# A change to a kernel

A Trainium2 kernel in raw Bass. Each change is traced through the code before it is run; then its result is given, and at the end why.

## The inputs

From the reference program:

~~~python
D_MODEL = 1024
BATCH = 1
SEQ = 512
DEPTH = 2
DEC_BATCH = 1
DEC_SEQ = 64
PAST_LEN = 1024
CHUNK = 64
HEAD_DIM = 64
A_HEADS = 4
A_WIDTH = A_HEADS * HEAD_DIM
A_BAND_CHUNKS = 8
A_WINDOW = A_BAND_CHUNKS * CHUNK
REL_MAX = 128
REL_SIZE = REL_MAX + CHUNK
B_HEADS = 8
B_WIDTH = B_HEADS * HEAD_DIM
Q_BLOCK = 128
C_GROUPS = 4
C_GROUP_W = 64
C_WIDTH = C_GROUPS * C_GROUP_W
C_CHUNK = 128
N_BRANCH = 3
P_TOTAL = 3 * A_WIDTH + 3 * B_WIDTH + B_HEADS + 2 * C_WIDTH + N_BRANCH * D_MODEL
D_FF = 2752
FFN_RES = 0.5
N_MOD = 9
RMS_EPS = 1e-6
NEG_INF = -1e30
FORGET_BIAS_INIT = 3.0
kernel_name = "hybrid_streaming_encoder_step"
_drawn_inputs = setup_inputs
def setup_inputs(seed: int = 0) -> dict:
    key = jax.random.key(seed)
    ks = jax.random.split(key, 26)
    def nrm(k, shape, s=1.0):
        return jax.random.normal(k, shape, jnp.float32) * s
    a_rows = min(A_WINDOW, PAST_LEN)
    return {
        "x_prompt": nrm(ks[0], (BATCH, SEQ, D_MODEL)),
        "x_sample": nrm(ks[1], (DEC_BATCH, DEC_SEQ, D_MODEL)),
        "c_prompt": nrm(ks[2], (BATCH, D_MODEL)),
        "c_sample": nrm(ks[3], (DEC_BATCH, D_MODEL)),
        "cache_a_k": nrm(ks[4], (DEPTH, DEC_BATCH, a_rows, A_HEADS, HEAD_DIM)),
        "cache_a_v": nrm(ks[5], (DEPTH, DEC_BATCH, a_rows, A_HEADS, HEAD_DIM)),
        "cache_b_k": nrm(ks[6], (DEPTH, DEC_BATCH, PAST_LEN, B_HEADS, HEAD_DIM)),
        "cache_b_v": nrm(ks[7], (DEPTH, DEC_BATCH, PAST_LEN, B_HEADS, HEAD_DIM)),
        "cache_b_logf": jax.nn.log_sigmoid(FORGET_BIAS_INIT + nrm(ks[8], (DEPTH, DEC_BATCH, PAST_LEN, B_HEADS))),
        "w_ada": nrm(ks[9], (DEPTH, D_MODEL, N_MOD * D_MODEL), 0.5 * D_MODEL ** -0.5),
        "b_ada": nrm(ks[10], (DEPTH, N_MOD * D_MODEL), 0.02),
        "norm_g": 1.0 + nrm(ks[11], (DEPTH, 6, D_MODEL), 0.01),
        "ffn_w1": nrm(ks[12], (DEPTH, 2, D_MODEL, 2 * D_FF), D_MODEL ** -0.5),
        "ffn_w2": nrm(ks[13], (DEPTH, 2, D_FF, D_MODEL), D_FF ** -0.5),
        "w_in": nrm(ks[14], (DEPTH, D_MODEL, P_TOTAL), D_MODEL ** -0.5),
        "b_forget": FORGET_BIAS_INIT + nrm(ks[15], (DEPTH, B_HEADS), 0.1),
        "b_gate": nrm(ks[16], (DEPTH, N_BRANCH * D_MODEL), 0.02),
        "a_rel_bias": nrm(ks[17], (DEPTH, A_HEADS, REL_SIZE), 0.5),
        "c_vnorm_g": 1.0 + nrm(ks[18], (DEPTH, C_WIDTH), 0.01),
        "c_spatial_w": nrm(ks[19], (DEPTH, C_GROUPS, C_CHUNK, C_CHUNK), C_CHUNK ** -0.5),
        "c_spatial_b": 1.0 + nrm(ks[20], (DEPTH, C_GROUPS, C_CHUNK), 0.1),
        "w_br_a": nrm(ks[21], (DEPTH, A_WIDTH, D_MODEL), A_WIDTH ** -0.5),
        "w_br_b": nrm(ks[22], (DEPTH, B_WIDTH, D_MODEL), B_WIDTH ** -0.5),
        "w_br_c": nrm(ks[23], (DEPTH, C_WIDTH, D_MODEL), C_WIDTH ** -0.5),
        "w_out": nrm(ks[24], (DEPTH, D_MODEL, D_MODEL), D_MODEL ** -0.5),
    }
def setup_inputs(seed=0):
    import zlib
    import numpy as np
    out = dict(_drawn_inputs(seed))
    spreads = {}
    factors = {'cache_b_logf': 46.388,
     'norm_g': 5.156,
     'b_gate': 8.0,
     'a_rel_bias': 3.011,
     'c_vnorm_g': 22.884,
     'cache_b_v': 3.444,
     'b_forget': 4.128}
    for name, (base, spread) in spreads.items():
        noise = np.random.default_rng([zlib.crc32(name.encode()), seed]).standard_normal(out[name].shape)
        drawn = base * np.exp(spread * noise) if base else spread * noise
        out[name] = jnp.asarray(drawn.astype(out[name].dtype))
    for name, factor in factors.items():
        out[name] = (out[name] * factor).astype(out[name].dtype)
    return out
~~~

## The kernel

This version passes the check below. Parts that the changes do not touch are left out, as marked.

~~~python
import numpy as np
import concourse.bass as bass
from concourse import mybir
F32 = mybir.dt.float32
F32R = mybir.dt.float32r
ACT = mybir.ActivationFunctionType
ALU = mybir.AluOpType
AXX = mybir.AxisListType.X
P = 128
D_MODEL = 1024
SEQ = 512
DEC = 64
TOK = SEQ + DEC
HALF = TOK // 2
DEPTH = 2
PAST = 1024
A_WIN = 512
HD = 64
A_HEADS, B_HEADS = 4, 8
CHUNK = 64
REL_MAX = 128
C_GROUPS = 4
D_FF = 2752
KD = D_MODEL // P
KF = -(-D_FF // P)
N_MOD = 9
N_ADA = N_MOD * KD
NT = 5
EPS = 1e-6
NEG = -1e30
FAR = 3e38
A_PAIRS, B_PAIRS = A_HEADS // 2, B_HEADS // 2
# ... lines 33 to 39 stand in the diff
EST, VAR, R1 = range(3)
SHIFT, TOTAL_P, INVERSE = range(3)
NCONST, NMASK = 2, 3
IDENT, ONES = range(NCONST)
TRI_GT, CAUSAL, TRI_LE = range(NMASK)
SH = 2
# ... lines 46 to 53 left out
TAIL = D_FF - (KF - 1) * P
# ... lines 55 to 64 left out
def running(counts):
    at, base = [0] * (len(counts[0]) - 1), {}
    for name, *n in counts:
        base[name] = tuple(at)
        at = [x + y for x, y in zip(at, n)]
    return base, tuple(at)
# ... lines 71 to 81 left out
def f2_count(l, ab, o):
    inside = [u for u in range(KD) if f2_tiles(u)[-1] % CHUNK_TILES != CHUNK_TILES - 1]
    return (2 * l + (ab == "b")) * len(inside) + sum(u <= o for u in inside)
# ... lines 85 to 94 left out
PIECES = (F2_PIECES, OUT_PIECES, F2_PIECES)
PIECE_AT = (0, len(F2_PIECES), len(F2_PIECES) + len(OUT_PIECES))
N_PIECES = sum(len(x) for x in PIECES)
# ... lines 98 to 101 left out
H_GROUPS = ((0, 1), (1, 2), (2, 4), (4, 6), (6, 8))
OUT_H = ((0, 4), (4, 6), (6, 8))
def pieces(j, b=None):
    want = BOTH if b is None else (b,)
    return [p for p, (_, halves) in enumerate(PIECES[j]) if halves == want]
# ... lines 107 to 112 left out
def columns(b):
    return slice(b * HALF, (b + 1) * HALF)
def moving(b):
    return columns(0) if b == 0 else slice(HALF, TOK + SH)
def spans(halves):
    all_spans = [(0, 0, slice(0, HALF)), (1, 0, slice(HALF, SEQ)), (1, 1, slice(SEQ, TOK))]
    return [s for s in all_spans if s[0] in halves]
# ... lines 120 to 123 left out
class Signal:
    def __init__(self, nc, name, per_layer, slots=0, step=1):
        self.sem = nc.alloc_semaphore(name)
        self.per_layer, self.slots, self.step = per_layer, slots, step
    def done(self, l, n):
        return (l * self.per_layer + n + 1) * self.step + self.slots
    def free(self, l, n):
# ... lines 131 to 136 stand in the diff
WORK = HEAD_WORK + (1, 1, 1, 1) * (TWINS - 1)
HEAD_UNITS = (0, 0, 0, 0, 1, 1, 1, 2)
def stage_work(st):
    n = STAGE_ENDS[st] - (STAGE_ENDS[st - 1] if st else LEAD)
    out = list(WORK)
    for at in (11, 19, 23, 15, 5, 3, 2, 22, 18, 14, 10, 7, 6):
        if sum(out) > n:
            out[at] -= 1
    assert sum(out) == n and min(out) >= 0, (st, n, out)
    return out
def taken_at(st, part):
    done, end = STAGE_ENDS[st - 1] if st else LEAD, st * TRI + (part + 1) * KD
    for step, n in enumerate(stage_work(st)):
        done += n
        if done >= end:
            at = step - len(HEAD_WORK)
            unit = HEAD_UNITS[step] if at < 0 else 2 + 2 * (at // 4) + (0, 1, 1, 2)[at % 4]
            return min(UNITS - 1, unit + (part == 1))
def unit_shape(u, cached):
    hh, i = UNIT[u]
    if i < 4:
        return hh, i, P, P * (i + 1), i + 1, [(0, P * (i + 1))]
# ... lines 159 to 172 stand in the diff
        n = int(np.prod(shape[1:])) * 4
        if at is None and n >= ALIGN * SLOTS:
            arena[0] = (arena[0] + ALIGN - 1) // ALIGN * ALIGN
        if at is None:
            at = arena[0]
            arena[0] += (n + 31) // 32 * 32
# ... lines 179 to 197 left out
    mask = sb("mask", [P, NMASK, P], at=ada_at)
# ... lines 199 to 201 left out
    const = sb("const", [P, NCONST, P])
# ... lines 203 to 211 left out
    row = sb("row", [P, 3, PROBS])
# ... lines 213 to 233 left out
    SC = PAST + DEC
    at = [att]
    def sa(name, shape, keep=True):
        t = sb(name, shape, at=at[0])
        if keep:
            at[0] += int(np.prod(shape[1:])) * 4
        return t
# ... lines 241 to 248 stand in the diff
    w_mix = sb("w_mix", [P, C_GROUPS, P], at=sp_at + NT * 1024)
    c_gain = sb("c_gain", [P, 256], at=sp_at + NT * 1024 + 2048)
    cache_k = sa("cache_k", [P, PAST])
    cache_v = sa("cache_v", [P, 8, P])
    q_st = sa("q_stage", [P, TOK])
    k_st = sa("k_stage", [P, TOK])
    v_st = sa("v_stage", [P, TOK])
    nxt = sa("next", [P, 3, TOK])
    v_tok = sa("v_tok", [P, NT, P])
    cache_f = sa("cache_f", [P, 8, B_HEADS])
    later_f = sa("later_f", [P, 8, B_HEADS])
    earlier_f = sa("earlier_f", [P, 4, B_HEADS])
    c_mix = sa("c_mix", [P, 2, TOK])
    logf = sa("logf", [P, NT, B_HEADS])
    b_forget = sa("b_forget", [P, B_HEADS])
    own_decay = sa("own_decay", [P, 2, P])
    b_gate = sa("b_gate", [P, 3, KD])
    assert at[0] <= nc.sbuf_usable_end
    ps = nc.alloc_psum_tensor("ps", [P, 8, 512], F32)
    pair = [ps[:, 2 * p:2 * p + 2, 0:HALF] for p in range(4)]
    sum_y = [ps[:, bank, 0:HALF] for bank in (4, 7)]
    def shifted(p):
        return ps[:, 2 * p + 1, HALF:HALF + SH]
    ada_ps = ps[:, 6, 0:ADA_COLS]
    ada_turn = ps[:, 7, 0:ADA_COLS]
    start_ps = ps[:, 5:7, 0:HALF]
    first_ps = ps[:, 7, 0:ADA_COLS]
    first_turn = [ps[:, 7, ADA_COLS:2 * ADA_COLS], ps[:, 1, 0:ADA_COLS]]
# ... lines 277 to 284 stand in the diff
    S = lambda *a, **k: Signal(nc, *a, **k)
    raw_full = [S(f"raw_full{s}", 0, step=16) for s in range(SLOTS)]
    hi_ready = S("hi_ready", 0)
    lo_ready = S("lo_ready", 0)
    chunk_done = S("chunk_done", 0)
    acc_free = [S(f"acc_free{s}", GROUP_N[s], 1) for s in (0, 1)]
    first_full = [S(f"first_full{s}", 0, step=16) for s in range(4)]
    first_used = S("first_used", 0)
    ada_full = [S(f"ada_full{s}", 0, step=16) for s in (0, 1)]
# ... lines 294 to 331 left out
    tail_in = S("tail_in", 2, step=32)
# ... lines 333 to 335 left out
    cond_in = S("cond_in", 0, step=16)
    h_in = S("h_in", 0, step=16)
    start_in = S("start_in", 0, step=16)
    small_in = S("small_in", 0, step=16)
    roll_out = S("roll_out", 2, step=16)
    mix_in = S("mix_in", 7, step=16)
# ... lines 342 to 352 left out
    vc_ready = S("vc_ready", 1)
    mixed = S("mixed", 1)
    mix_ready = S("mix_ready", 1)
    strip_in = S("strip_in", A_PAIRS, step=16)
    ck_in = S("ck_in", NP - 1, step=16)
# ... lines 358 to 364 stand in the diff
    k_staged = S("k_staged", NP)
    v_staged = S("v_staged", NP)
    v_turned = S("v_turned", NP)
    v_ready = S("v_ready", NP)
    scores_ready = S("scores_ready", NSEG)
    scores_taken = S("scores_taken", NSEG, 2)
    exp_ready = S("exp_ready", NP * UNITS)
    norm_ready = S("norm_ready", NP * UNITS)
    prob_turned = S("prob_turned", NP * UNITS, PROBS)
    prob_t_ready = S("prob_t_ready", NP * UNITS, 1)
    o_summed = S("o_summed", NP * TWINS, 1)
    o_high = S("o_high", NP * TWINS + 2)
    o_taken = S("o_taken", NP * TWINS + 2, 1)
    oc_made = S("oc_made", 2)
    branch_done = S("branch_done", 2 * KD)
    out_kv = S("out_kv", 2 * NP, step=16)
    kv_free = S("kv_free", NP, 1)
    out_small = S("out_small", 2, step=16)
    out_h = S("out_h", 0, step=16)
    def x_index(n, b, k):
        return (n * 2 + b) * KD + k
    def h_index(j, b, k):
        return (j * 2 + b) * len(H_GROUPS) + next(i for i, (k0, k1) in enumerate(H_GROUPS) if k0 <= k < k1)
    def shifts(l, n):
        at = (l * N_MOD + 3 * n) * KD
# ... lines 390 to 398 left out
    def _(sp):
        sp.dma_start(cond[:, :, :], ins["cond"]).then_inc(cond_in.sem, 16)
        sp.dma_start(h[:, :, :], ins["x"]).then_inc(h_in.sem, 16)
        for name, dst in (("const", const[:, :, :]), ("b_ada", ada_all[:, :, :])):
# ... lines 403 to 412 left out
        def mixer_inputs(l):
# ... lines 414 to 418 left out
            sp.dma_start(mask[:, :, :], ins["mask"]).then_inc(mix_in.sem, 16)
            sp.dma_start(b_gate[:, :, :].rearrange("p a b -> p (a b)"), row_of("b_gate", l)).then_inc(mix_in.sem, 16)
            sp.dma_start(cache_k[:, :], row_of("ck_b", l * B_PAIRS)).then_inc(first_ck_in.sem, 16)
            sp.dma_start(cache_v[:, :, :].rearrange("p t n -> p (t n)"), row_of("cv_b", l * B_PAIRS)
                         ).then_inc(first_cv_in.sem, 16)
        def load(l, ph, i, src, index):
# ... lines 425 to 427 left out
            sp.dma_start(w_in[:, c % SLOTS, :], src[index:index + 1, :, :].rearrange("a p n -> p (a n)")
# ... lines 429 to 434 left out
        for l in range(DEPTH):
# ... lines 436 to 439 left out
            for name, out in (("cache_a_k", "roll_k"), ("cache_a_v", "roll_v")):
                sp.dma_start(outs[out][l:l + 1, :, :], ins[name][l:l + 1, DEC:A_WIN, :]).then_inc(roll_out.sem, 16)
# ... lines 442 to 461 left out
        for b in BOTH:
            for k0, k1 in OUT_H:
                sp.wait_ge(h_ready.sem, h_ready.done(DEPTH - 1, h_index(2, b, k1 - 1)))
                sp.dma_start(outs["h"][:, k0:k1, columns(b)], h[:, k0:k1, columns(b)]).then_inc(out_h.sem, 16)
    @block.tensor
    def _(pe):
        credits(pe, [prob_turned, o_summed])
        mm, turn_in = nc.tensor.matmul, nc.tensor.transpose
        def split_tile(out, c, t, hi, lo, cols, first, last, halves=BOTH):
# ... lines 471 to 487 left out
        def pair_free(l, ph, p, i):
            pe.wait_ge(acc_free[p].sem, acc_free[p].free(l, GROUP_AT[ph][p] + i))
        def whole_chunk(l, ph, i, p, group, hi, lo, cols, gate=None):
# ... lines 491 to 500 left out
        def sum_of_y(l, j, b):
            pe.wait_ge(y_added.sem, y_added.done(l, last_piece(j, b)))
            mm(sum_y[b], const[:, ONES, :], acc_y[:, columns(b)], start=True, stop=True).then_inc(sum_y_ready.sem, 1)
        def bands_of_h(l, j, b, k0):
            pe.wait_ge(sq_h_ready.sem, sq_h_ready.done(l, x_index(j, b, k0 + BANDS - 1)))
# ... lines 506 to 515 left out
        def first_group(l, ph, n):
            j = (l, n - 1) if n else (l - 1, 2)
            first = (l, n) == (0, 0)
# ... lines 519 to 546 left out
        def start_squares():
            for k0 in (0, BANDS):
                pe.wait_ge(start_sq.sem, start_sq.done(0, k0 + BANDS - 1))
# ... lines 550 to 663 left out
        def project_ahead(l, j):
            if j < (NP - 1) * TRI:
                project_tile(l, 2 + j // TRI, j % TRI)
            elif j < (NP - 1) * TRI + 2 * KD:
# ... lines 668 to 695 left out
        def before_pairs(l):
# ... lines 697 to 701 left out
            for t in range(NT):
                m = P if t < 4 else DEC
                r = turn_in(ps[0:m, 4, t * 8:t * 8 + 8], nxt[0:8, 2, t * P:t * P + m], const[0:8, IDENT, 0:8])
# ... lines 705 to 707 left out
            for t in range(NT):
                m = P if t < 4 else DEC
                for c in (0, 1):
                    at = (t % 2) * 256 + c * P
                    r = turn_in(ps[0:m, 5 + t // 2, at:at + P], nxt[:, c, t * P:t * P + m], const[:, IDENT, :])
# ... lines 713 to 715 left out
            mm(ps[0:B_HEADS, 4, 128:128 + DEC], logf[0:DEC, 4, :], mask[0:DEC, TRI_LE, 0:DEC],
               start=True, stop=True)
            pe.wait_ge(vc_copied.sem, vc_copied.done(l, 0))
            for t in range(4):
                o = ps[0:B_HEADS, 7, t * P:(t + 1) * P]
                mm(o, logf[:, t, :], mask[:, TRI_LE, :], start=True, stop=t == 0)
                if t:
                    mm(o, earlier_f[:, t, :], const[:, ONES, :], start=False, stop=True)
            for t in range(8):
                o = ps[0:B_HEADS, 5 + t // 4, (t % 4) * P:(t % 4 + 1) * P]
                r = mm(o, cache_f[:, t, :], mask[:, TRI_GT, :], start=True, stop=t == 7)
                if t < 7:
                    r = mm(o, later_f[:, t, :], const[:, ONES, :], start=False, stop=True)
# ... lines 729 to 732 left out
            for T in (0, 1):
                for hh in (0, 1):
                    g, rows = 2 * T + hh, slice(HD * hh, HD * hh + HD)
                    for n in range(4):
                        mm(ps[rows, 5 + T, n * P:(n + 1) * P], v_tok_c[:, n, g * HD:(g + 1) * HD],
                           w_mix[:, g, :], start=True, stop=True)
                    r = mm(ps[rows, 7, T * DEC:(T + 1) * DEC], v_tok_c[0:DEC, 4, g * HD:(g + 1) * HD],
                           w_mix[0:DEC, g, 0:DEC], start=True, stop=True)
            r.then_inc(mixed.sem, 1)
            project(l, 2, 6, LEAD)
        def stage(l, st, cached, seg0, work):
            base = st * UNITS
# ... lines 745 to 751 stand in the diff
                for hh in (0, 1):
                    rows = slice(hh * HD, hh * HD + HD)
                    if i == 4 and c0 >= cached:
# ... lines 755 to 772 stand in the diff
                n, u = st * TWINS + pair_no, 2 * pair_no
                _, i, m, nk, nb, _ = unit_shape(u, cached)
                pe.wait_ge(prob_t_ready.sem, prob_t_ready.done(l, base + u + 1))
                pe.wait_ge(o_taken.sem, o_taken.free(l, n))
                if i == 4:
                    landed = cv_in.done(l, st - 1) if st else first_cv_in.done(l, 0)
                    pe.wait_ge(cv_in.sem if st else first_cv_in.sem, landed)
                for b in range(nb):
                    w = min(P, nk - b * P)
                    for hh in (0, 1):
                        cols = slice(hh * HD, hh * HD + HD)
                        if i < 4:
# ... lines 785 to 792 stand in the diff
            pe.wait_ge(o_taken.sem, o_taken.free(l, st * TWINS))
            for t in range(NT):
                m = P if t < 4 else DEC
                out = turned[:, t * P:(t + 1) * P] if t < 4 else v_more
                r = turn_in(out, v_st[:, t * P:t * P + m], const[:, IDENT, :])
            r.then_inc(v_turned.sem, 1)
            work()
            pe.wait_ge(q_staged.sem, q_staged.done(l, st))
            pe.wait_ge(k_staged.sem, k_staged.done(l, st))
# ... lines 802 to 811 stand in the diff
                scores(SAMPLE, 2)
            work()
            pe.wait_ge(v_ready.sem, v_ready.done(l, st))
            weigh(0)
            work()
            for pair_no in range(1, TWINS):
                if pair_no + 1 < TWINS:
                    scores(pair_no + 1)
                for u in (2 * pair_no, 2 * pair_no + 1):
# ... lines 821 to 823 left out
                weigh(pair_no)
                work()
        def merge(l):
            for m in range(KD):
# ... lines 828 to 833 left out
                if m == 0:
                    pe.wait_ge(o_taken.sem, o_taken.done(l, NP * TWINS + 1))
# ... lines 836 to 844 left out
        for l in range(DEPTH):
# ... lines 846 to 848 left out
            for b in range(B_PAIRS):
                stage(l, b, PAST, b * SEGS_B, projected(l, b))
            for a in range(A_PAIRS):
                stage(l, B_PAIRS + a, A_WIN, B_PAIRS * SEGS_B + a * SEGS_A, projected(l, B_PAIRS + a))
# ... lines 853 to 856 left out
    def _(act):
        credits(act, [prob_t_ready, acc_free[0]])
        A, copy = nc.scalar.activation, nc.scalar.copy
        begun = [0]
        def split_hi():
# ... lines 862 to 866 left out
            copy(w_hi[:, c % SLOTS, :], w_in[:, c % SLOTS, :]).then_inc(hi_ready.sem, 1)
        def chunk_over(l, ph, i):
            act.wait_ge(chunk_done.sem, chunk_done.done(0, chunk(l, ph, i)))
        def ffn_up(l, ab):
# ... lines 871 to 881 left out
            for i in range(KF - 1):
# ... lines 883 to 889 left out
                for g, part in ((0, slice(0, SEQ)), (1, slice(SEQ, TOK))):
                    r = A(sil[:, i, part], sil[:, i, part], ACT.Silu, bias=c_col[:, 2 * (i % 2), g:g + 1])
                r.then_inc(sil_ready.sem, 1)
                act.wait_ge(hid_ready.sem, hid_ready.done(l, mine + i))
                copy(hid_hi[:, i, :], hid[:, i, :]).then_inc(prod_hi.sem, 1)
# ... lines 895 to 901 left out
            copy(hid_hi[:, KF - 1, :], tail_hid[:, :]).then_inc(prod_hi.sem, 1)
# ... lines 903 to 919 left out
        def evict(l, j, p):
            o, halves = PIECES[j][p]
            n, out = PIECE_AT[j] + p, y_pair(j, o)[0]
            act.wait_ge(y_added.sem, y_added.free(l, n))
            if halves == BOTH:
                A(two(sq[:, n % 2, 0:TOK]), pair[out], ACT.Square).then_inc(sq_ready.sem, 1)
            else:
                A(sq[:, n % 2, columns(halves[0])], pair[out][:, halves[0], :], ACT.Square).then_inc(sq_ready.sem, 1)
# ... lines 928 to 946 left out
        def high_shift(l, n):
            copy(x_hi[:, :, TOK:TOK + SH], shifts(l, n)).then_inc(shift_high.sem, 1)
# ... lines 949 to 956 left out
        def boundary(l, j, done):
            for b in BOTH:
# ... lines 959 to 968 left out
                for k in range(KD):
                    act.wait_ge(h_ready.sem, h_ready.done(l, h_index(j, b, k)))
                    make_x(nl, n, b, k)
                    if b == 0:
                        if k == 1:
                            split_hi()
                        late = pieces(j, 1)
# ... lines 976 to 985 left out
        def ffn_down(l, ab, j):
# ... lines 987 to 992 left out
            def full(o):
# ... lines 994 to 1003 left out
            full_tiles(l, j, full)
            boundary(l, j, half)
        def out_down(l):
            def full(i):
# ... lines 1008 to 1016 left out
            full_tiles(l, 1, full)
# ... lines 1018 to 1028 left out
        def before_pairs(l):
            for s in range(3):
                chunk_over(l, "tri", s)
                copy(c_col[:, s, :], shifted(s))
                r = copy(two(nxt[:, s, :]), pair[s])
# ... lines 1034 to 1045 left out
            for t in range(NT):
                m = P if t < 4 else DEC
                src = ps[0:m, 5 + t // 2, (t % 2) * 256:(t % 2) * 256 + 256]
                A(v_tok_c[0:m, t, :], src, ACT.Square, accum_out=c_stat[0:m, 0, t:t + 1])
            act.drain()
            for t in range(NT):
                m = P if t < 4 else DEC
                src = ps[0:m, 5 + t // 2, (t % 2) * 256:(t % 2) * 256 + 256]
                copy(v_tok_c[0:m, t, :], src)
# ... lines 1055 to 1060 left out
            nc.scalar.mul(f_rows[:, 0:SEQ], ps[0:B_HEADS, 7, :], -1.0)
            copy(f_rows[:, SEQ:SEQ + PAST].rearrange("p (b n) -> p b n", b=2), ps[0:B_HEADS, 5:7, :])
            nc.scalar.mul(f_rows[:, SEQ + PAST:SEQ + SC], ps[0:B_HEADS, 4, 128:128 + DEC], -1.0
# ... lines 1064 to 1069 left out
        def take_v(l, T):
            act.wait_ge(v_scaled.sem, v_scaled.done(l, T - 1))
            act.wait_ge(kv_free.sem, kv_free.free(l, T - 1))
            for g, part in ((0, slice(0, SEQ)), (1, slice(SEQ, TOK))):
                r = A(v_st[:, part], nxt[:, 2, part], ACT.Identity, bias=c_col[:, 5, g:g + 1])
            r.then_inc(v_staged.sem, 1)
        def stage_q(l, st):
            act.wait_ge(q_scaled.sem, q_scaled.done(l, st))
            for g, part in ((0, slice(0, SEQ)), (1, slice(SEQ, TOK))):
                r = A(q_st[:, part], nxt[:, 0, part], ACT.Identity, bias=c_col[:, 3, g:g + 1], scale=HD ** -0.5)
            r.then_inc(q_staged.sem, 1)
        def stage(l, st, cached, seg0, o_tile, last):
            base = st * UNITS
            split_hi()
            act.wait_ge(v_turned.sem, v_turned.done(l, st))
            copy(v_tok[:, 0:4, :].rearrange("p t n -> p (t n)"), turned)
# ... lines 1086 to 1106 stand in the diff
                n = st * TWINS + pair_no
                act.wait_ge(o_summed.sem, o_summed.done(l, n))
                copy(o_hi[:, o_tile, i * P:i * P + m], att_out[:, 0:m]).then_inc(o_high.sem, 1)
            expo(0)
            expo(1)
            for u in range(UNITS):
                if u and u % 2 == 0:
# ... lines 1114 to 1121 stand in the diff
                if u in (3, 6):
                    split_hi()
                if last and u == UNITS - 3:
                    stage_q(l, st + 1)
            take_o(TWINS - 1)
        def merge(l):
            act.preload_act_table(ACT.Sigmoid)
            for m in range(KD):
                g0, g1 = GROUP_AT["gate"]
                for br, (s, group) in enumerate(((0, g0 + 3 * m), (1, g1 + 3 * m), (0, g0 + 3 * m + 1))):
# ... lines 1132 to 1134 left out
                    for g, part in ((0, slice(0, SEQ)), (1, slice(SEQ, TOK))):
                        r = A(sig[:, br, part], sig[:, br, part], ACT.Sigmoid, bias=c_col[:, br, g:g + 1])
# ... lines 1137 to 1139 left out
                copy(m_hi[:, m, :], msum[:, :]).then_inc(prod_hi.sem, 1)
# ... lines 1141 to 1157 left out
        for l in range(DEPTH):
# ... lines 1159 to 1161 left out
            for b in range(B_PAIRS):
                stage(l, b, PAST, b * SEGS_B, b + A_PAIRS, True)
            seg0 = B_PAIRS * SEGS_B
            stage(l, B_PAIRS, A_WIN, seg0, 0, True)
            stage(l, B_PAIRS + 1, A_WIN, seg0 + SEGS_A, 1, False)
            for c in (0, 1):
                act.wait_ge(oc_made.sem, oc_made.done(l, c))
                copy(o_hi[:, NP + c, :], nxt[:, c, :]).then_inc(o_high.sem, 1)
# ... lines 1170 to 1175 left out
    def _(dve):
        credits(dve, [acc_free[1], y_added, scores_taken, o_taken])
        V = nc.vector
# ... lines 1179 to 1187 left out
        def ffn_up(l, ab):
# ... lines 1189 to 1193 left out
            for i in range(KF - 1):
# ... lines 1195 to 1199 left out
                elif i == 1:
# ... lines 1201 to 1241 left out
        def add_y(l, j, p):
            o, halves = PIECES[j][p]
# ... lines 1244 to 1251 left out
            else:
                dve.wait_ge(y_added.sem, y_added.done(l, n - 1))
                V.tensor_tensor(total, total, more, ALU.add).then_inc(y_added.sem, 1)
# ... lines 1255 to 1274 left out
        def norm_of_y(l, j, b):
            cols = columns(b)
# ... lines 1277 to 1282 left out
        def new_h(l, j, b, i):
            k0, k1 = H_GROUPS[i]
# ... lines 1285 to 1367 left out
        def ada_copy(src):
            V.tensor_copy(ada_sum[:, :], src).then_inc(ada_copied.sem, 1)
# ... lines 1370 to 1400 left out
        def forget(l):
# ... lines 1402 to 1436 left out
            for t in range(2, 4):
                dve.drain()
                V.tensor_tensor(earlier_f[:, t, :], earlier_f[:, t - 1, :], logf[:, t - 1, :], ALU.add)
            for t in range(5, -1, -1):
                dve.drain()
                r = V.tensor_tensor(later_f[:, t, :], later_f[:, t + 1, :], cache_f[:, t + 1, :], ALU.add)
            r.then_inc(f_sums_in.sem, 1)
        def before_pairs(l):
            norm_of_h(l, 0)
            for group in ((2,), (0, 1)):
# ... lines 1447 to 1451 left out
                for s in group:
                    for g, part in ((0, slice(0, SEQ)), (1, slice(SEQ, TOK))):
                        V.tensor_scalar(nxt[:, s, part], nxt[:, s, part], c_col[:, s, g:g + 1], None, ALU.add)
# ... lines 1455 to 1461 left out
            below = mask[:, TRI_LE:TRI_LE + 1, :].to_broadcast((P, C_GROUPS, P))
# ... lines 1463 to 1466 left out
            for t in range(NT):
                m = P if t < 4 else DEC
# ... lines 1469 to 1476 left out
            for T in (0, 1):
                V.tensor_tensor(c_mix[:, T, 0:SEQ].rearrange("p (t n) -> p t n", t=4),
                                ps[:, 5 + T, :].rearrange("p (t n) -> p t n", t=4),
                                c_bias[:, T:T + 1, :].to_broadcast((P, 4, P)), ALU.add)
                r = V.tensor_tensor(c_mix[:, T, SEQ:TOK], ps[:, 7, T * DEC:(T + 1) * DEC], c_bias[:, T, 0:DEC],
                                    ALU.add)
# ... lines 1483 to 1486 left out
        def take_q(l, T):
# ... lines 1488 to 1491 left out
            V.tensor_scalar(c_col[:, 3, :], shifted(0), HD ** -0.5, None, ALU.mult).then_inc(acc_free[0].sem, 1)
# ... lines 1493 to 1510 left out
        def stage_k(l, st):
            if st:
                dve.wait_ge(scores_ready.sem, scores_ready.done(l, last_segment(st - 1)))
            dve.wait_ge(kv_free.sem, kv_free.free(l, st))
            for g, part in ((0, slice(0, SEQ)), (1, slice(SEQ, TOK))):
                r = V.tensor_scalar(k_st[:, part], nxt[:, 1, part], c_col[:, 4, g:g + 1], None, ALU.add)
            r.then_inc(k_staged.sem, 1)
# ... lines 1518 to 1562 stand in the diff
                dve.wait_ge(o_high.sem, o_high.done(l, n))
                V.tensor_tensor(o_lo[:, o_tile, cols], att_out[:, 0:m], o_hi[:, o_tile, cols], ALU.subtract
                                ).then_inc(o_taken.sem, 1)
            if last:
                take_q(l, st + 2)
            else:
                take_u(l, 0)
            split_lo()
            logits(0)
            logits(1)
# ... lines 1573 to 1585 stand in the diff
                    split_lo()
                if not last and u == taken_at(st, 1):
                    take_u(l, 1)
                if last and u == taken_at(st, 1):
                    take_k(l, st + 2)
                if last and u == taken_at(st, 2):
                    take_v(l, st + 2)
                if last and u == max(UNITS - 3, taken_at(st, 1)):
                    stage_k(l, st + 1)
            take_o(TWINS - 1)
        def merge(l):
            for m in range(KD):
                g0, g1 = GROUP_AT["gate"]
                for br, s in enumerate((0, 1, 0)):
# ... lines 1600 to 1603 left out
                    V.tensor_scalar(c_col[:, br, :], shifted(s), b_gate[:, br, m:m + 1], None, ALU.add
# ... lines 1605 to 1615 left out
                V.tensor_tensor(msum[:, :], msum[:, :], mtmp[:, :], ALU.add)
# ... lines 1617 to 1621 left out
                V.tensor_tensor(msum[:, :], msum[:, :], mtmp[:, :], ALU.add).then_inc(merged.sem, 1)
# ... lines 1623 to 1649 left out
        for l in range(DEPTH):
# ... lines 1651 to 1653 left out
            for b in range(B_PAIRS):
                stage(l, b, PAST, b * SEGS_B, b + A_PAIRS, True)
            seg0 = B_PAIRS * SEGS_B
            stage(l, B_PAIRS, A_WIN, seg0, 0, True)
            stage(l, B_PAIRS + 1, A_WIN, seg0 + SEGS_A, 1, False)
            dve.drain()
            for c in (0, 1):
                for g, part in ((0, slice(0, SEQ)), (1, slice(SEQ, TOK))):
                    V.scalar_tensor_tensor(out=nxt[:, c, part], in0=nxt[:, c, part], scalar=c_col[:, 6 + c, g:g + 1],
                                           in1=c_mix[:, c, part], op0=ALU.add, op1=ALU.mult)
            dve.drain()
            dve.sem_inc(oc_made.sem, 2)
            for c in (0, 1):
                dve.wait_ge(o_high.sem, o_high.done(l, NP * TWINS + c))
                V.tensor_tensor(o_lo[:, NP + c, :], nxt[:, c, :], o_hi[:, NP + c, :], ALU.subtract
                                ).then_inc(o_taken.sem, 1)
# ... lines 1670 to 1675 left out
    def _(pool):
        pool.sem_inc(kv_free.sem, kv_free.slots)
        def dma(dst, src, signal):
            nc.gpsimd.dma_start(dst, src).then_inc(signal.sem, 16)
        def row_of(name, index):
            return ins[name][index:index + 1, :, :].rearrange("a p n -> (a p) n")
        def ada_load(l, ab, s):
            for n in ada_slot(l, ab, s):
# ... lines 1684 to 1687 left out
                dma(ada_w[:, n % 2, :], row_of("ada", n), ada_full[n % 2])
# ... lines 1689 to 1691 left out
        def caches(l, ab, index):
            n = PAST if ab == "b" else A_WIN
            dma(cache_k[:, 0:n], row_of("ck_" + ab, index), ck_in)
            dma(cache_v[:, 0:n // P, :].rearrange("p t n -> p (t n)"), row_of("cv_" + ab, index), cv_in)
        def strip_rows(l, a):
            dma(strip[:, :, :].rearrange("p a n -> p (a n)"), row_of("strip", l * A_PAIRS + a), strip_in)
# ... lines 1698 to 1703 stand in the diff
                logf[:, :, :].rearrange("p t h -> p (t h)"), out_small)
            pool.wait_ge(f_rows_ready.sem, f_rows_ready.done(l, 0))
            dma(scratch[l:l + 1, :, :].rearrange("a h n -> (a h) n"), f_rows[:, :], rows_out)
            pool.wait_ge(vc_ready.sem, vc_ready.done(l, 0))
            dma(outs["vc"][l:l + 1, :, :].rearrange("a p n -> (a p) n"), v_tok_c[0:DEC, 4, :], out_small)
            pool.wait_ge(rows_out.sem, rows_out.done(l, 0))
# ... lines 1710 to 1716 stand in the diff
                dma(outs["kv"][l:l + 1, :, t:t + 1, :].rearrange("a p t n -> (a p) (t n)"), src[:, :],
                    out_kv)
            pool.wait_ge(out_kv.sem, out_kv.done(l, 2 * st + 1))
            pool.sem_inc(kv_free.sem, 1)
            if after is None:
# ... lines 1722 to 1731 stand in the diff
            if after == "b":
                decay_rows(l, st + 1, decay_p, 0, SEQ, decay_p_in)
            else:
                strip_rows(l, st + 1 - B_PAIRS)
        for l in range(DEPTH):
            ada_loads(l, "a")
            mixer_outputs(l)
            for b in range(B_PAIRS - 1):
                stage(l, b, b + 4, b + 8, "b")
            stage(l, B_PAIRS - 1, B_PAIRS + 3, B_PAIRS + 7, "a")
            stage(l, B_PAIRS, 0, 2, "a")
            stage(l, B_PAIRS + 1, 1, 3, None)
# ... lines 1744 to 1749 left out
def constants():
    j, k = np.arange(P)[:, None], np.arange(P)[None, :]
    out = np.zeros((P, NCONST, P), np.float32)
    out[:, IDENT] = j == k
    out[:, ONES] = 1.0
    mask = np.zeros((P, NMASK, P), np.float32)
    mask[:, TRI_GT] = j > k
    mask[:, TRI_LE] = j <= k
    mask[:, CAUSAL] = np.where(k > j, np.float32(NEG), np.float32(0))
    return out, mask
def tiles(w, k_tiles, chunks):
    n, rows, cols = w.shape
    kt = k_tiles // chunks
    w = w.reshape(n, chunks, kt, P, cols // P, P)
    return np.ascontiguousarray(w.transpose(0, 4, 1, 3, 2, 5)).reshape(n * (cols // P) * chunks, P, kt * P)
def layout(v):
# ... lines 1766 to 1771 left out
    g["const"], g["mask"] = constants()
# ... lines 1773 to 1777 left out
    full = w1[..., 0:D_FF - TAIL].reshape(DEPTH * 2, D_MODEL, 2, KF - 1, P).transpose(0, 1, 3, 2, 4)
    w1 = np.concatenate([full.reshape(DEPTH * 2, D_MODEL, -1),
# ... lines 1780 to 1786 left out
    fb0 = 3 * A_HEADS * HD + 3 * B_HEADS * HD
# ... lines 1788 to 1793 left out
    for first, heads in ((3 * A_HEADS * HD, B_HEADS), (0, A_HEADS)):
        for pr in range(heads // 2):
            triples += [column_tile(first + part * heads * HD + pr * P) for part in range(3)]
# ... lines 1797 to 1806 left out
    g["c_bias"] = np.broadcast_to(cb, (DEPTH, 2, 2, HD, P)).transpose(0, 2, 3, 1, 4).reshape(DEPTH, P, 2 * P)
    g["cache_f"] = f["cache_b_logf"][:, 0].reshape(DEPTH, 8, P, B_HEADS).transpose(0, 2, 1, 3).reshape(DEPTH, P, 64)
    g["c_spatial"] = f["c_spatial_w"].transpose(0, 3, 1, 2).reshape(DEPTH, P, C_GROUPS * P)
    for name in ("cache_a_k", "cache_a_v"):
        g[name] = f[name].reshape(DEPTH, A_WIN, A_HEADS * HD)
    p, c = np.arange(P)[:, None], np.arange(STRIP)[None, :]
    rel = np.clip(p - (c - 512), -(CHUNK - 1), REL_MAX) + CHUNK - 1
    strip = f["a_rel_bias"][:, :, rel].transpose(0, 2, 1, 3)
    strip = np.where(((p < CHUNK) & (c >= 512 + CHUNK))[None, :, None, :], np.float32(NEG), strip)
# ... lines 1816 to 1841 left out
    def sample(t, heads, before=None):
# ... lines 1843 to 1852 left out
~~~

## The check

Each version is built for the chip and then run in the instruction-level simulator with its race detector on. The run must end, and the outputs must be finite and agree with the reference within bounds. A version can fail by a data race, a semaphore race, a deadlock, NaN or inf, wrong values, a read of memory that it has not written, or a refusal by the build. The simulator fills memory that was never written with NaN and refuses most reads of bytes that still belong to an earlier tile.

## Change 1, to the kernel above

~~~diff
--- before.py
+++ after.py
@@ -33,7 +33,7 @@
 NP = A_PAIRS + B_PAIRS
 UNITS = 10
 TWINS = UNITS // 2
-SEGS_A, SEGS_B = 12, 14
+SEGS_A, SEGS_B = 10, 11
 NSEG = B_PAIRS * SEGS_B + A_PAIRS * SEGS_A
 PROBS = 3
 STRIP = 640
@@ -131,6 +131,8 @@
         return l * self.per_layer + n + 1
 UNIT = [(hh, i) for i in (0, 4, 3, 2, 1) for hh in (0, 1)]
 SAMPLE = 1
+SU = 2 * SAMPLE
+S_PART = 4
 LEAD = 11
 STAGE_ENDS = (35, 59, 83, 107, 130, (NP - 1) * TRI + 4 * KD)
 HEAD_WORK = (1, 1, 2, 2, 1, 2, 1, 1)
@@ -159,14 +161,18 @@
     nk = cached + DEC
     return hh, i, DEC, nk, cached // P + 1, [(c, min(c + 512, nk)) for c in range(0, nk, 512)]
 def segment(u, e, cached):
-    u0 = u // 2 * 2
-    return sum(len(unit_shape(v, cached)[5]) for v in range(u0)) + 2 * e + u - u0
+    n = len(unit_shape(SU, cached)[5])
+    return u if u < SU else SU + e if u == SU else u - 2 + n
 def last_of_unit(u, cached):
     return segment(u, len(unit_shape(u, cached)[5]) - 1, cached)
+def sample_blocks(part, cached):
+    blocks = [(b, P) for b in range(cached // P)] + [(cached // P, DEC)]
+    return blocks[:S_PART] if part == 0 else blocks[S_PART:]
 def last_segment(st):
     return min(st + 1, B_PAIRS) * SEGS_B + max(0, st + 1 - B_PAIRS) * SEGS_A - 1
 def last_user(u):
-    return u - PROBS if u >= PROBS else max(v for v in range(UNITS) if v % PROBS == u) - UNITS
+    v = u - PROBS if u >= PROBS else max(v for v in range(UNITS) if v % PROBS == u) - UNITS
+    return SU + 1 if v == SU else v
 def build_program(nc, ins, outs):
     arena = [(nc.sbuf_base + 31) // 32 * 32]
     def sb(name, shape, dt=F32, at=None):
@@ -241,8 +247,9 @@
     f_rows = sa("f_rows", [B_HEADS, SEQ + SC], keep=False)
     prob = sa("prob", [P, PROBS, SC])
     prob_t = sa("prob_t", [P, 2, TOK])
+    samples_t = prob_t[:, :, :].rearrange("p a n -> p (a n)")
     sp_at = at[0]
-    decay_s = sa("decay_s", [P, 2, SC])
+    decay_s = sa("decay_s", [P, SC])
     decay_p = sa("decay_p", [P, 2, SEQ])
     strip = sb("strip", [P, 2, STRIP], at=sp_at)
     v_tok_c = sb("v_tok_c", [P, NT, 256], at=sp_at)
@@ -277,8 +284,8 @@
     score = [ps[:, 4, :], ps[:, 5, :]]
     turned = ps[:, 6, :]
     att_out = ps[:, 7, 0:P]
-    turned_more = ps[:, 7, 256:256 + DEC]
-    v_more = ps[0:DEC, 7, 320:320 + P]
+    turned_more = ps[0:DEC, 7, 256:256 + P]
+    v_more = ps[0:DEC, 7, 384:384 + P]
     scratch = nc.dram_tensor("f_scratch", (DEPTH, B_HEADS, SEQ + SC), F32, kind="Internal").ap()
     def two(ap):
         return ap.rearrange("p (b n) -> p b n", b=2)
@@ -358,7 +365,7 @@
     cv_in = S("cv_in", NP - 1, step=16)
     first_ck_in = S("first_ck_in", 1, step=16)
     first_cv_in = S("first_cv_in", 1, step=16)
-    decay_s_in = S("decay_s_in", B_PAIRS, step=16)
+    decay_s_in = S("decay_s_in", B_PAIRS, step=32)
     decay_p_in = S("decay_p_in", B_PAIRS, step=16)
     rows_out = S("rows_out", 1, step=16)
     q_staged = S("q_staged", NP)
@@ -745,7 +752,8 @@
             def scores(pair_no, e=0):
                 _, i, m, _, _, segs = unit_shape(2 * pair_no, cached)
                 c0, c1 = segs[e]
-                pe.wait_ge(scores_taken.sem, scores_taken.free(l, seg0 + segment(2 * pair_no + 1, e, cached)))
+                n = segment(2 * pair_no, e, cached) + (pair_no != SAMPLE)
+                pe.wait_ge(scores_taken.sem, scores_taken.free(l, seg0 + n))
                 if i == 4 and e == 0:
                     landed = ck_in.done(l, st - 1) if st else first_ck_in.done(l, 0)
                     pe.wait_ge(ck_in.sem if st else first_ck_in.sem, landed)
@@ -755,18 +763,28 @@
                         k = k_st[rows, SEQ:TOK]
                     else:
                         k = cache_k[rows, c0:c1] if i == 4 else k_st[rows, c0:c1]
-                    mm(score[hh][0:m, 0:c1 - c0], q_st[rows, i * P:i * P + m], k, start=True, stop=True
-                       ).then_inc(scores_ready.sem, 1)
+                    out = score[hh][0:m, 0:c1 - c0] if i < 4 else score[e % 2][rows, 0:c1 - c0]
+                    r = mm(out, q_st[rows, i * P:i * P + m], k, start=True, stop=True)
+                    if i < 4 or hh:
+                        r.then_inc(scores_ready.sem, 1)
             def turn(u):
                 hh, i, m, nk, nb, _ = unit_shape(u, cached)
                 n = base + u
                 pe.wait_ge(norm_ready.sem, norm_ready.done(l, n))
                 pe.wait_ge(prob_t_ready.sem, prob_t_ready.free(l, n))
-                if nb > 8:
-                    pe.wait_ge(o_taken.sem, o_taken.free(l, st * TWINS + u // 2))
+                if u // 2 == SAMPLE:
+                    blocks = sample_blocks(u - SU, cached)
+                    if blocks[-1][0] >= 2 * S_PART:
+                        pe.wait_ge(o_taken.sem, o_taken.free(l, st * TWINS + SAMPLE))
+                    for b, w in blocks:
+                        at = b % S_PART * P
+                        out = turned[0:w, at:at + P] if b < 2 * S_PART else turned_more
+                        r = turn_in(out, prob[:, SU % PROBS, b * P:b * P + w], const[:, IDENT, :])
+                    r.then_inc(prob_turned.sem, 1)
+                    return
                 for b in range(nb):
                     w = min(P, nk - b * P)
-                    out = turned[0:w, b * m:(b + 1) * m] if b < 8 else turned_more[0:w, :]
+                    out = turned[0:w, b * m:(b + 1) * m]
                     r = turn_in(out, prob[0:m, u % PROBS, b * P:b * P + w], const[0:m, IDENT, 0:m])
                 r.then_inc(prob_turned.sem, 1)
             def weigh(pair_no):
@@ -785,8 +803,11 @@
                             v = v_tok[:, b, cols]
                         else:
                             v = cache_v[:, b, cols] if b < nb - 1 else v_tok[0:w, 4, cols]
-                        r = mm(att_out[cols, 0:m], v, prob_t[0:w, hh, b * m:(b + 1) * m],
-                               start=b == 0, stop=b == nb - 1)
+                        if i < 4:
+                            pt = prob_t[0:w, hh, b * m:(b + 1) * m]
+                        else:
+                            pt = samples_t[0:w, b * P + hh * HD:b * P + hh * HD + m]
+                        r = mm(att_out[cols, 0:m], v, pt, start=b == 0, stop=b == nb - 1)
                 r.then_inc(o_summed.sem, 1)
             work()
             pe.wait_ge(v_staged.sem, v_staged.done(l, st))
@@ -802,10 +823,10 @@
             scores(0)
             work()
             scores(SAMPLE)
+            scores(SAMPLE, 1)
             work()
             turn(0)
             work()
-            scores(SAMPLE, 1)
             turn(1)
             work()
             if cached == PAST:
@@ -1086,21 +1107,26 @@
             copy(v_tok[0:DEC, 4, :], v_more).then_inc(v_ready.sem, 1)
             def expo(u):
                 hh, i, m, nk, nb, _ = unit_shape(u, cached)
-                p = u % PROBS
+                p, m = u % PROBS, P if u == SU else m
                 act.wait_ge(scores_taken.sem, scores_taken.done(l, seg0 + last_of_unit(u, cached)))
                 A(prob[0:m, p, 0:nk], prob[0:m, p, 0:nk], ACT.Exp, scale=-1.0, bias=row[0:m, SHIFT, p:p + 1],
-                  accum_out=row[0:m, TOTAL_P, p:p + 1]).then_inc(exp_ready.sem, 1)
+                  accum_out=row[0:m, TOTAL_P, p:p + 1]).then_inc(exp_ready.sem, 2 if u == SU else 1)
             def take_turned(u):
                 hh, i, m, nk, nb, _ = unit_shape(u, cached)
                 n = base + u
                 act.wait_ge(prob_turned.sem, prob_turned.done(l, n))
                 act.wait_ge(o_summed.sem, o_summed.free(l, st * TWINS + u // 2))
-                part = nk % P
-                full = nb - 1 if part else nb
-                r = copy(prob_t[:, hh, 0:full * m], turned[:, 0:full * m])
-                if part:
-                    src = turned[0:part, full * m:nb * m] if full < 8 else turned_more[0:part, :]
-                    r = copy(prob_t[0:part, hh, full * m:nb * m], src)
+                if i < 4:
+                    r = copy(prob_t[:, hh, 0:nk], turned[:, 0:nk])
+                else:
+                    blocks = sample_blocks(u - SU, cached)
+                    full = [b * P for b, w in blocks if w == P]
+                    if full:
+                        r = copy(samples_t[:, full[0]:full[-1] + P], turned[:, 0:len(full) * P])
+                    b, w = blocks[-1]
+                    if w < P:
+                        src = turned_more if b >= 2 * S_PART else turned[0:w, 0:P]
+                        r = copy(samples_t[0:w, b * P:b * P + P], src)
                 r.then_inc(prob_t_ready.sem, 1)
             def take_o(pair_no):
                 _, i, m, _, _, _ = unit_shape(2 * pair_no, cached)
@@ -1114,8 +1140,8 @@
                     take_o(u // 2 - 1)
                 take_turned(u)
                 if u == 1:
-                    expo(2)
-                if 0 < u < UNITS - 2:
+                    expo(SU)
+                if 1 < u < UNITS - 2:
                     expo(u + 2)
                 if last and u == taken_at(st, 2):
                     take_v(l, st + 2)
@@ -1518,45 +1544,64 @@
         def stage(l, st, cached, seg0, o_tile, last):
             base = st * UNITS
             is_b = cached == PAST
-            def logits(u, part=slice(None)):
+            def logits(u):
                 hh, i, m, nk, nb, segs = unit_shape(u, cached)
-                p, first = u % PROBS, part.start in (None, 0)
-                if first:
-                    dve.wait_ge(prob_turned.sem, prob_turned.done(l, base + last_user(u)))
-                if first and is_b and hh == 0 and i in (0, 4):
-                    sem = decay_s_in if i else decay_p_in
-                    dve.wait_ge(sem.sem, sem.done(l, st))
+                p = u % PROBS
+                dve.wait_ge(prob_turned.sem, prob_turned.done(l, base + last_user(u)))
                 if not is_b and u == 0:
                     dve.wait_ge(strip_in.sem, strip_in.done(l, st - B_PAIRS))
-                if first and is_b and hh == 0:
-                    late = decay_p[:, :, i * P:i * P + P] if i < 4 else decay_s[0:m, :, PAST:SC]
-                    causal = mask[0:m, CAUSAL:CAUSAL + 1, 0:m].to_broadcast((m, 2, m))
-                    V.tensor_tensor(own_decay[0:m, :, 0:m], late, causal, ALU.add)
+                if u == SU:
+                    sample_logits(p, nk - m, segs)
+                    return
+                if is_b and u == 0:
+                    dve.wait_ge(decay_p_in.sem, decay_p_in.done(l, st))
+                if is_b and hh == 0:
+                    causal = mask[:, CAUSAL:CAUSAL + 1, :].to_broadcast((P, 2, P))
+                    V.tensor_tensor(own_decay[:, :, :], decay_p[:, :, i * P:i * P + P], causal, ALU.add)
                     dve.drain()
-                shift = row[0:m, SHIFT, p:p + 1]
-                for e, (c0, c1) in list(enumerate(segs))[part]:
-                    bank = score[hh]
-                    dve.wait_ge(scores_ready.sem, scores_ready.done(l, seg0 + segment(u, e, cached)))
-                    for k0, k1 in ((c0, nk - m), (nk - m, nk)) if is_b and c0 < nk - m < c1 else ((c0, c1),):
+                shift = row[:, SHIFT, p:p + 1]
+                dve.wait_ge(scores_ready.sem, scores_ready.done(l, seg0 + segment(u, 0, cached)))
+                for k0, k1 in ((0, nk - m), (nk - m, nk)) if is_b and nk > m else ((0, nk),):
+                    if not is_b:
+                        d = strip[:, hh, 512 - P * i:512 - P * i + nk]
+                    elif k0 == nk - m:
+                        d = own_decay[:, hh, :]
+                    else:
+                        d = decay_p[:, hh, 0:k1]
+                    if k0:
+                        dve.drain()
+                    r = V.tensor_tensor_reduce(prob[:, p, k0:k1], score[hh][:, k0:k1], d, -1.0,
+                                               shift if k0 else FAR, ALU.add, ALU.min, shift)
+                r.then_inc(scores_taken.sem, 1)
+            def sample_logits(p, own, segs):
+                halves = [(hh, slice(hh * HD, hh * HD + HD)) for hh in (0, 1)]
+                if is_b:
+                    dve.wait_ge(decay_s_in.sem, decay_s_in.done(l, st))
+                    for hh, rows in halves:
+                        V.tensor_tensor(own_decay[rows, 0, 0:DEC], decay_s[rows, PAST:SC], mask[rows, CAUSAL, rows],
+                                        ALU.add)
+                    dve.drain()
+                for e, (k0, k1) in enumerate(segs):
+                    dve.wait_ge(scores_ready.sem, scores_ready.done(l, seg0 + segment(SU, e, cached)))
+                    if k0:
+                        dve.drain()
+                    for hh, rows in ((0, slice(0, P)),) if is_b else halves:
                         if not is_b:
-                            k = k0 + (512 - P * i if i < 4 else 0)
-                            d = strip[0:m, hh, k:k + k1 - k0]
-                        elif k0 == nk - m:
-                            d = own_decay[0:m, hh, 0:m]
+                            d = strip[rows, hh, k0 + hh * DEC:k1 + hh * DEC]
                         else:
-                            d = (decay_p if i < 4 else decay_s)[0:m, hh, k0:k1]
-                        if k0:
-                            dve.drain()
-                        r = V.tensor_tensor_reduce(prob[0:m, p, k0:k1], bank[0:m, k0 - c0:k1 - c0], d, -1.0,
+                            d = own_decay[rows, 0, 0:DEC] if k0 == own else decay_s[rows, k0:k1]
+                        shift = row[rows, SHIFT, p:p + 1]
+                        r = V.tensor_tensor_reduce(prob[rows, p, k0:k1], score[e % 2][rows, 0:k1 - k0], d, -1.0,
                                                    shift if k0 else FAR, ALU.add, ALU.min, shift)
                     r.then_inc(scores_taken.sem, 1)
             def normalize(u):
                 m, nk, p = *unit_shape(u, cached)[2:4], u % PROBS
+                m = P if u == SU else m
                 dve.wait_ge(exp_ready.sem, exp_ready.done(l, base + u))
                 V.reciprocal(row[0:m, INVERSE, p:p + 1], row[0:m, TOTAL_P, p:p + 1])
                 dve.drain()
                 V.tensor_scalar(prob[0:m, p, 0:nk], prob[0:m, p, 0:nk], row[0:m, INVERSE, p:p + 1], None, ALU.mult
-                                ).then_inc(norm_ready.sem, 1)
+                                ).then_inc(norm_ready.sem, 2 if u == SU else 1)
             def take_o(pair_no):
                 _, i, m, _, _, _ = unit_shape(2 * pair_no, cached)
                 n, cols = st * TWINS + pair_no, slice(i * P, i * P + m)
@@ -1573,13 +1618,12 @@
             for u in range(UNITS):
                 if u % 2 == 0:
                     normalize(u)
-                    normalize(u + 1)
+                    if u != SU:
+                        normalize(u + 1)
                 if u and u % 2 == 0:
                     take_o(u // 2 - 1)
                 if u == 1:
-                    for e in range(len(unit_shape(2 * SAMPLE, cached)[5])):
-                        logits(2, slice(e, e + 1))
-                        logits(3, slice(e, e + 1))
+                    logits(SU)
                 elif 1 < u < UNITS - 2:
                     logits(u + 2)
                 if u in (4, 7):
@@ -1698,6 +1742,10 @@
         def decay_rows(l, b, dst, c0, c1, signal):
             src = scratch[l:l + 1, b * 2:b * 2 + 2, c0:c1].rearrange("a h n -> (a h) n")
             dma(dst[:, :, :], src.partition_broadcast(P), signal)
+        def sample_decay_rows(l, b):
+            for hh in (0, 1):
+                src = scratch[l:l + 1, b * 2 + hh:b * 2 + hh + 1, SEQ:SEQ + SC].rearrange("a h n -> (a h) n")
+                dma(decay_s[hh * HD:hh * HD + HD, :], src.rearrange("h n -> (h n)").partition_broadcast(HD), decay_s_in)
         def mixer_outputs(l):
             pool.wait_ge(f_sums_in.sem, f_sums_in.done(l, 0))
             dma(outs["logf"][l:l + 1, :, :].rearrange("a p n -> (a p) n"),
@@ -1710,7 +1758,7 @@
             decay_rows(l, 0, decay_p, 0, SEQ, decay_p_in)
             pool.wait_ge(mixed.sem, mixed.done(l, 0))
             pool.wait_ge(out_small.sem, out_small.done(l, 1))
-            decay_rows(l, 0, decay_s, SEQ, SEQ + SC, decay_s_in)
+            sample_decay_rows(l, 0)
         def stage(l, st, k_tile, v_tile, after):
             for staged, src, t in ((k_staged, k_st, k_tile), (v_staged, v_st, v_tile)):
                 pool.wait_ge(staged.sem, staged.done(l, st))
@@ -1722,10 +1770,10 @@
                 return
             pool.wait_ge(o_summed.sem, o_summed.done(l, st * TWINS + SAMPLE))
             if after == "b":
-                seen = st * SEGS_B + last_of_unit(2 * SAMPLE + 1, PAST)
+                seen = st * SEGS_B + last_of_unit(SU, PAST)
                 pool.wait_ge(scores_taken.sem, scores_taken.done(l, seen))
                 caches(l, "b", l * B_PAIRS + st + 1)
-                decay_rows(l, st + 1, decay_s, SEQ, SEQ + SC, decay_s_in)
+                sample_decay_rows(l, st + 1)
             else:
                 caches(l, "a", l * A_PAIRS + st + 1 - B_PAIRS)
             pool.wait_ge(scores_taken.sem, scores_taken.done(l, last_segment(st)))
~~~

### Trace

**Step 1. The hunks, in order.**
- SEGS_A/B go from 12, 14 to 10, 11. SU = 2 and S_PART = 4 are new.
- `segment`, `sample_blocks` and `last_user` change: units 2 and 3 now share one probability slot.
- `samples_t` is a flat view of `prob_t`. `decay_s` shrinks from [P,2,SC] to [P,SC].
- `turned_more` becomes 64 x 128 at bank 7 columns 256:384, and `v_more` moves to 384:512.
- `decay_s_in` has step 32.
- PE: `scores` puts both sample heads in one bank on partition halves. `turn` and `weigh` use 128-wide blocks, and the second sample scores come earlier.
- ACT: `expo` and `take_turned` follow, with increments of 2 for SU.
- DVE: `logits` is split, with a new `sample_logits`. `normalize` increments by 2.
- Pool: `sample_decay_rows` issues two DMAs into halves of `decay_s`. `seen` is changed.

**Step 2. Segment counts.** For cached = 1024, nk is 1088 and there are three pieces, so n = 3. Units 0, 1 give 0, 1; SU gives 2, 3, 4; unit 4 gives 5; unit 9 gives 10. The total is 11. For cached = 512 there are two pieces, unit 4 gives 4 and unit 9 gives 9, total 10. Both constants match.

**Step 3. Are the score banks free in time?** `scores_taken` has 2 credits, so `free(n)` waits for segment n-2.
- Pair 0 uses n = 1 and waits for the previous stage's last segment.
- Sample pieces use n = 2, 3, 4: piece 0 (bank 4) waits for segment 0, piece 1 (bank 5) for segment 1, piece 2 (bank 4) for segment 2.
- Pair 2 uses n = 6 and waits for segment 4; in an A stage n = 5 waits for segment 3.

Each matches the bank's last reader. `if i < 4 or hh:` gives one `scores_ready` per sample piece, on the later matmul, and the Trainium skill states that matmuls complete in program order. The two heads write different quadrants, and the zero region is per bank and quadrant, so neither clears the other's bits.

**Step 4. Probability slots.** SU uses slot 2 and waits for unit 8 of the stage before. Unit 5 uses slot 2, and `last_user(5)` is 2, mapped to 3, so it waits for both transposes. Unit 6 waits for unit 3, stricter than needed. Could that lock? Turn 3 needs `norm_ready` base+4, which normalize(SU) supplies with its 2, and `take_o(0)`, which DVE does at u = 2 before logits(5) at u = 3. There is no cycle.

**Step 5. Transposed sample.** Part 0 covers blocks 0 to 3 and part 1 covers 4 to 8 (B) or 4 alone (A). Block 8 lands in `turned_more` after the `o_taken.free` wait. ACT writes `samples_t[0:64, 1024:1152]`, and the view holds 2 * 576 = 1152 columns, an exact fit. In A the part-1 `full` list is empty and block 4 is read from `turned[0:w, 0:P]`, where PE put it. `weigh` reads columns b*128 + hh*64. Both take_turned calls wait for weigh(0) through `o_summed.free`, so `prob_t` is not overwritten early.

**Step 6. Strip and decay values.** Head 1 now sits on rows 64 to 127, and `k0 + hh * DEC` keeps p - c unchanged. The last column is 576 + 64 = 640 = STRIP. For the B own block, `mask[rows, CAUSAL, rows]` is the same triangle. Both inputs start on the same partitions, so the quadrants agree. Expo and normalize cover 128 rows, all of which the halves have written. Nothing is wrong here.

**Step 7. decay_s_in.** Two DMAs of 16 each make a step of 32, and DVE waits for the full 32, so a partial count cannot pass.

**Step 8. What does the smaller `decay_s` move?** `sa` advances `at[0]` by the free bytes. Offsets from `sp_at`, before:
- `decay_s` 0 to 8704, `decay_p` 8704 to 12800.

After:
- `decay_s` 1088 * 4 = 4352, so 0 to 4352.
- `decay_p` 2 * 512 * 4 = 4096, so 4352 to 8448.

The overlays keep fixed offsets:
- `strip`: 0 to 5120.
- `v_tok_c` (NT * 256 * 4): 0 to 5120.
- `w_mix` at `sp_at + NT * 1024`: 5120 to 7168.
- `c_gain` at `sp_at + NT * 1024 + 2048`: 7168 to 8192.

All four formerly lay wholly under `decay_s`. Now `decay_p` covers the tail of `v_tok_c`, all of `w_mix`, all of `c_gain` and 768 bytes of `strip`.

**Step 9. Strip against decay_p.** `strip_rows` follows `scores_taken.done(l, last_segment(st))`, and DVE's reads of `decay_p` precede those increments. That overlap is ordered.

**Step 10. Mixer tiles against decay_p.** Pool in `mixer_outputs` does, in order, after the `logf` DMA: wait `f_rows_ready`; DMA `f_rows` to scratch; wait `vc_ready`; DMA `outs["vc"]` from `v_tok_c[0:DEC, 4, :]`; wait `rows_out`; `decay_rows(l, 0, decay_p, 0, SEQ, decay_p_in)`; only then wait `mixed` and `out_small`; then the sample decay rows. The waits that protect the overlays stand after the `decay_p` load and guarded `decay_s` alone.

PE reads `w_mix[:, g, :]` and `v_tok_c[:, n, ...]` in the loop ending in `r.then_inc(mixed.sem, 1)`. These matmuls are issued after the `f_rows` sums, so `f_rows_ready` and `rows_out` say nothing about them. `vc_ready` concerns the finished `v_tok_c`, which is an input of those matmuls, not their end. The left-out PE waits before that loop can only hold PE back, not Pool. So the broadcast may write 5120 to 7168 of all partitions while PE still reads `w_mix`, unordered.

**Step 11. A second pair.** The `outs["vc"]` DMA reads block 4 of `v_tok_c`, bytes 4096 to 5120. The `decay_p` DMA writes from 4352. Between them Pool waits only on `rows_out`, a different DMA; `out_small.done(l, 1)` is awaited afterwards. The Trainium skill says DMAs through the same engine are not ordered and only the completion semaphore orders them. This is unordered too, in every layer.

**Step 12. Weighing.** The merged sample arithmetic, counts, slots and shapes hold. The layout change puts `decay_p` over live mixer tiles, with its load issued before the `mixed` and `out_small` waits. On an unlucky schedule the mixed weights would also be wrong values, but the missing order exists on every schedule and the race detector should meet it first, in layer 0. The forecast is a data race in SBUF on `decay_p` against `w_mix` and `v_tok_c`.

Verdict before the run: it fails with a data race (chance of passing: 4 in 100).

### Result

The version failed with a data race.

~~~text
RaceCondition: Single-core race (core 0)
WRITE(decay_p_98) without proper synchronization with prior op READ(v_tok_c_100) that updates out_small to 32, but this WRITE only waited on out_small >= 16. Both are SDMA packets (numbered per (queue, engine) ring, over the whole run, in the order their producers registered them): prior is packets on SWDGE queue 0 (qPoolDynamic) engines 0,1,2,3,4,5,6,7,8,9,10,11,12,13,14,15 (#50 on engine 0); current is packets on SWDGE queue 0 (qPoolDynamic) engines 0,1,2,3,4,5,6,7,8,9,10,11,12,13,14,15 (#51 on engine 0): the two DMAs spray these bytes over their engines differently (or the simulator does no [cut]
Prior Instruction I-30863 :  PL DMACopy wait:S[vc_ready]>=1 out=[dt.float32@out_vc_set:[[256, 64], [1, 256]]] in=[dt.float32@v_tok_c_100_set+1024:[[1280, 64], [1, 256]]] queue=qPoolDynamic mode=Copy oob_is_err=True cce_op=AluOpType.bypass single_packet=False ant_dge_precooked=False  update:S[out_small]+=16
Current Instruction I-30865 :  PL DMACopy wait:S[rows_out]>=16 out=[dt.float32@decay_p_98_set:[[1024, 128], [512, 2], [1, 512]]] in=[dt.float32@f_scratch_set:[[0, 128], [1600, 2], [1, 512]]] queue=qPoolDynamic mode=Copy oob_is_err=True cce_op=AluOpType.bypass single_packet=False ant_dge_precooked=False  update:S[decay_p_in]+=16
~~~

## Trying a fix

Step 11 found this pair: I-30863 reads `v_tok_c` and brings `out_small` to 32; I-30865 writes `decay_p`, ordered only past 16. Step 10's `w_mix` overlap has the same cause. Both waits, `mixed` and `out_small`, must precede this load; moving it keeps the smaller `decay_s`.

~~~diff
--- before.py
+++ after.py
@@ -1756,7 +1756,7 @@
             dma(outs["vc"][l:l + 1, :, :].rearrange("a p n -> (a p) n"), v_tok_c[0:DEC, 4, :], out_small)
             pool.wait_ge(rows_out.sem, rows_out.done(l, 0))
-            decay_rows(l, 0, decay_p, 0, SEQ, decay_p_in)
             pool.wait_ge(mixed.sem, mixed.done(l, 0))
             pool.wait_ge(out_small.sem, out_small.done(l, 1))
+            decay_rows(l, 0, decay_p, 0, SEQ, decay_p_in)
             sample_decay_rows(l, 0)
         def stage(l, st, k_tile, v_tile, after):
~~~

The load of `decay_p` now follows both the `vc` read and the mixer matmuls. The counts stay the same, and `mixed` depends on no pair stage, so no deadlock is expected. The remaining risk is the next layer: `w_mix` and `c_gain` are reloaded over `decay_p` behind left-out waits, likely late enough because `cache_k` must also be free by then. A hidden fault in the merged sample path is less likely. Chance of passing: 87 in 100.

The patched version failed with a data race.

~~~text
RaceCondition: Single-core race (core 0)
WRITE(sig_91) without proper synchronization with prior op READ(next_108) which is DVE instruction #813, but this WRITE is only synchronized with DVE instructions through #812.
Prior Instruction I-27521 : DVE TensorTensor wait:S[o_high]>=31 out=[dt.float32r@o_lo_88_set+3456:[[4608, 128], [1, 576]]] in=[dt.float32@next_108_set:[[1728, 128], [1, 576]], dt.float32r@o_hi_87_set+3456:[[4608, 128], [1, 576]]] op=AluOpType.subtract  update:S[o_taken]++1
Current Instruction I-27529 : DVE TensorTensor wait:S[chunk_done]>=90 out=[dt.float32@sig_91_set+576:[[1728, 128], [1, 576]]] in=[dt.float32@ps_set+1024:[[4096, 128], [512, 2], [1, 288]], dt.float32@r2_73_set:[[576, 128], [1, 576]]] op=AluOpType.mult 
~~~

### A second try, on top of the first

The first fault is gone; the same shrink shows in another overlay. Instruction #813 reads `next_108` for `o_lo` tile 6 (offset 3456 = 6 * 576). The current write fills `sig_91` from 576, branch 1, behind `chunk_done` >= 90 and synchronized only through DVE #812. No changed line touches this order. What changed is the address: `nxt` comes from `sa` after `decay_s`, so it moved down 2 * 1088 * 4 - 4352 = 4352 bytes. The line that allocates `sig` is left out; it likely has a fixed place under the old `nxt`. A repair has to give `nxt` its old offset. Reserving the freed 4352 bytes directly behind the smaller `decay_s` does that for every later `sa` tile, and lifts `decay_p` off `w_mix`, `c_gain`, `v_tok_c` and `strip`.

~~~diff
--- before.py
+++ after.py
@@ -251,4 +251,5 @@
     sp_at = at[0]
     decay_s = sa("decay_s", [P, SC])
+    at[0] = sp_at + 2 * SC * 4
     decay_p = sa("decay_p", [P, 2, SEQ])
     strip = sb("strip", [P, 2, STRIP], at=sp_at)
~~~

`decay_p` starts again at `sp_at` + 8704, and every later tile returns to the address of the passing kernel, so `sig` meets `next` no more than it did there. The space total equals the old one, so the assertion on `sbuf_usable_end` holds. The later `decay_p` load from the first try stays valid and adds no cycle. What remains is a fault in the merged sample path that the layout races hid, perhaps late in a layer or in values. Chance of passing: 91 in 100.

The patched version passed the check.

The run confirms that restoring the old offsets removes the second race in the simulator; the patched version was not run on a chip. It cures both faults but gives up the space saved by the smaller `decay_s`. The first try's "must precede this load" no longer holds: `decay_p` now starts at 8704, past every overlay printed there, so that reorder is likely spare order. The place of `sig` was guessed. The gap could also stand after `decay_p`, with the reorder kept (not run); that would rest on left-out waits before the next layer's loads of `w_mix` and `c_gain`. The second try's "has to give `nxt` its old offset" is too strict: an order between the last reads of `nxt` and each write of the merge over it would also do (not run).

## Why change 1 failed

For the first race the rule is the order within one ring, for which see also the Trainium skill's DMA page: a later packet's write follows an earlier packet's read only on the same queue of the same engine, and nothing orders DMAs across the 16 engines. A wait on the completion semaphore does it. Before the change, `pool.wait_ge(out_small.sem, out_small.done(l, 1))` stood ahead of the load of `decay_s`, the only one of the two decay buffers over the mixer tiles; `decay_p` lay beyond them. On a chip the output could receive decay values (not run).

The second race has the same origin on the far side of the arena. `sa` hands out addresses one after another, so a smaller tile moves all the tiles placed after it, while buffers with their own `at` stay. The race detector asks for an order between a write and an earlier instruction's read of the same bytes even when both run on one engine, and by the message the merge has none for this pair. What protected it before the change was likely the distance between the two buffers: the line that places `sig` is left out, but putting the old addresses back was enough to pass.

The trace in hindsight. The forecast of a data race was right. Steps 8 and 11 decided it and hold: step 8 has the offsets, step 11 the pair that the first message reports. Only the reason that step 11 gives is too wide: within one ring a later write does follow an earlier read, and this pair is unordered because the two DMAs spray these bytes over the engines differently.

Step 8 compared the moved `decay_p` with the four tiles pinned near `sp_at`, and did not follow the shift on to the tiles allocated after it. The run after the first try shows that gap: `next` had moved as well, and met `sig` in the merge.

Step 10's race, `decay_p` over `w_mix` before `mixed`, follows from the printed order, but no message reports it. The patched version does not have it, since `w_mix` ends at 7168 and `decay_p` starts at 8704.

The pass of the patched version bears out, in the simulator, the counts, slots and deadlock doubts closed in steps 2 to 7.

To carry over. When a buffer that shares an arena shrinks, recompute the offset of every buffer placed after it, to the end of the arena, against tiles pinned to fixed offsets, and check that the waits guarding those tiles stand before the moved buffer's load and before each write over its new place.
